# A change to a kernel

A Trainium2 kernel in Tile. Each change is traced through the code before it is run; then its result is given, and at the end why.

## The inputs

From the reference program:

~~~python
D_MODEL = 1024
BATCH = 1
SEQ = 1024
DEPTH = 2
N_MIXERS = 2
N_A_LAYERS = (DEPTH + N_MIXERS - 1) // N_MIXERS
N_B_LAYERS = DEPTH // N_MIXERS
D_FF = 4 * D_MODEL
RMS_EPS = 1e-6
ROPE_THETA = 10000.0
N_MOD = 6
D_RNN = 1280
LRU_BLOCKS = 5
LRU_BLOCK = D_RNN // LRU_BLOCKS
CONV_WIDTH = 4
LRU_C = 8.0
N_HEADS = 16
HEAD_DIM = D_MODEL // N_HEADS
KV_DIM = HEAD_DIM
IDX_HEADS = 8
IDX_DIM = 64
TOPK_MAX = 256
Q_BLOCK = 128
B_WIDTHS = (N_HEADS * HEAD_DIM, KV_DIM, KV_DIM, IDX_HEADS * IDX_DIM, IDX_DIM, IDX_HEADS)
B_IN = sum(B_WIDTHS)
B_SPLITS = tuple(int(v) for v in np.cumsum(B_WIDTHS)[:-1])
kernel_name = "hybrid_rglru_dsa_adaln_trunk"
_drawn_inputs = setup_inputs
def setup_inputs(seed: int = 0) -> dict:
    key = jax.random.key(seed)
    ks = iter(jax.random.split(key, 32))
    f32 = jnp.float32
    def nrm(shape, scale):
        return jax.random.normal(next(ks), shape, f32) * scale
    x = nrm((BATCH, SEQ, D_MODEL), 1.0)
    c = nrm((BATCH, D_MODEL), 1.0)
    norm_mix_g = 1.0 + nrm((DEPTH, D_MODEL), 0.02)
    norm_ffn_g = 1.0 + nrm((DEPTH, D_MODEL), 0.02)
    ada_w = nrm((DEPTH, D_MODEL, N_MOD * D_MODEL), D_MODEL ** -0.5)
    ada_b = nrm((DEPTH, N_MOD * D_MODEL), 0.01)
    a_w_in = nrm((N_A_LAYERS, D_MODEL, 2 * D_RNN), D_MODEL ** -0.5)
    a_conv_w = nrm((N_A_LAYERS, CONV_WIDTH, D_RNN), CONV_WIDTH ** -0.5)
    a_conv_b = nrm((N_A_LAYERS, D_RNN), 0.01)
    a_gate_r_w = nrm((N_A_LAYERS, LRU_BLOCKS, LRU_BLOCK, LRU_BLOCK), LRU_BLOCK ** -0.5)
    a_gate_r_b = nrm((N_A_LAYERS, D_RNN), 0.01)
    a_gate_i_w = nrm((N_A_LAYERS, LRU_BLOCKS, LRU_BLOCK, LRU_BLOCK), LRU_BLOCK ** -0.5)
    a_gate_i_b = nrm((N_A_LAYERS, D_RNN), 0.01)
    a_pow = jax.random.uniform(next(ks), (N_A_LAYERS, D_RNN), f32, 0.9, 0.999)
    s = a_pow ** (1.0 / LRU_C)
    a_lambda = jnp.log(s) - jnp.log1p(-s)
    a_w_out = nrm((N_A_LAYERS, D_RNN, D_MODEL), D_RNN ** -0.5)
    b_w_in = nrm((N_B_LAYERS, D_MODEL, B_IN), D_MODEL ** -0.5)
    b_q_norm_g = 1.0 + nrm((N_B_LAYERS, HEAD_DIM), 0.02)
    b_k_norm_g = 1.0 + nrm((N_B_LAYERS, KV_DIM), 0.02)
    b_w_out = nrm((N_B_LAYERS, N_HEADS * HEAD_DIM, D_MODEL), (N_HEADS * HEAD_DIM) ** -0.5)
    ffn_w1 = nrm((DEPTH, D_MODEL, D_FF), D_MODEL ** -0.5)
    ffn_w2 = nrm((DEPTH, D_FF, D_MODEL), D_FF ** -0.5)
    return {"x": x, "c": c, "norm_mix_g": norm_mix_g, "norm_ffn_g": norm_ffn_g,
            "ada_w": ada_w, "ada_b": ada_b, "a_w_in": a_w_in, "a_conv_w": a_conv_w,
            "a_conv_b": a_conv_b, "a_gate_r_w": a_gate_r_w, "a_gate_r_b": a_gate_r_b,
            "a_gate_i_w": a_gate_i_w, "a_gate_i_b": a_gate_i_b, "a_lambda": a_lambda,
            "a_w_out": a_w_out, "b_w_in": b_w_in, "b_q_norm_g": b_q_norm_g,
            "b_k_norm_g": b_k_norm_g, "b_w_out": b_w_out, "ffn_w1": ffn_w1, "ffn_w2": ffn_w2}
def setup_inputs(seed=0):
    import zlib
    import numpy as np
    out = dict(_drawn_inputs(seed))
    spreads = {}
    factors = {'norm_mix_g': 3.127,
     'norm_ffn_g': 3.694,
     'a_conv_b': 3.728,
     'a_gate_r_b': 8.0,
     'a_gate_i_b': 8.0,
     'b_q_norm_g': 24.32,
     'b_k_norm_g': 29.172}
    for name, (base, spread) in spreads.items():
        noise = np.random.default_rng([zlib.crc32(name.encode()), seed]).standard_normal(out[name].shape)
        drawn = base * np.exp(spread * noise) if base else spread * noise
        out[name] = __import__('jax').numpy.asarray(drawn.astype(out[name].dtype))
    for name, factor in factors.items():
        out[name] = (out[name] * factor).astype(out[name].dtype)
    return out
~~~

## The kernel

This version passes the check below. Parts that the changes do not touch are left out, as marked.

~~~python
from contextlib import ExitStack
import numpy as np
import concourse.bass as bass
import concourse.tile as tile
from concourse import mybir
from concourse.masks import make_identity
FT = mybir.dt.float32
FR = mybir.dt.float32r
BF = mybir.dt.bfloat16
I32 = mybir.dt.int32
AF = mybir.ActivationFunctionType
OP = mybir.AluOpType
# ... lines 13 to 17 left out
P = 128
FF = 4096
# ... lines 20 to 40 left out
class Norm:
# ... lines 42 to 53 left out
    def stat(self, sums=None):
# ... lines 55 to 65 left out
        for c in range(4):
            nc.vector.tensor_scalar(self.dg[:, c * P:(c + 1) * P], T.ident, r2[:, c:c + 1], None, op0=OP.mult)
    def bc(self, keep=None):
        T, nc = self.T, self.T.nc
        ps = T.ps()
        nc.tensor.matmul(ps, T.ones, self.dg, start=True, stop=True)
        if keep is not None:
            self.rstd = keep
            nc.scalar.copy(self.rstd, ps)
# ... lines 75 to 93 left out
class FFN:
    NP = FF // 256
    def __init__(self, T, l, g2, hx, tail=None):
        self.T, self.l, self.g2, self.hx, self.tail = T, l, g2, hx, tail
# ... lines 98 to 109 left out
    def f1(self, p, h, square="dve", mid=None):
        T, nc = self.T, self.T.nc
        pd = T.pd()
        for kt in range(KT):
# ... lines 114 to 116 left out
            for j in range(2):
                s = slice(j * P, (j + 1) * P)
                T.mm3(pd[:, j], (wh[:, kt % 4, s], wl[:, kt % 4, s]), self.hx[h][kt], kt == 0, kt == KT - 1)
        for j in range(2):
            r = T.tmp("r")
# ... lines 122 to 127 left out
            nc.scalar.copy(qh, r)
# ... lines 129 to 131 left out
    def f2(self, ps_, h, load=False):
        for _ in self.f2_steps(ps_, h, load):
            pass
    def f2_steps(self, ps_, h, load=False):
        T, nc = self.T, self.T.nc
        kk = [(p, j) for p in ps_ for j in range(2)]
        for m in range(KT):
            if load and m % 4 == 0:
                for p in ps_:
                    self.load2(p, m // 4)
            ps = T.ps()
            s = slice(m % 4 * P, (m % 4 + 1) * P)
            for k, (p, j) in enumerate(kk):
                wh, wl = self.W2[p, m // 4]
                T.mm3(ps, (wh[:, j, s], wl[:, j, s]), self.H[p, h, j], k == 0, k == len(kk) - 1)
            xt = T.x[h, m]
            nc.vector.scalar_tensor_tensor(xt, ps, self.g2[:, m:m + 1], xt, op0=OP.mult, op1=OP.add)
            if self.tail and ps_[-1] == self.NP - 1:
                self.tail(h, m)
            T.pump(T.npump)
            yield
    def single(self, h, p0=0, p1=NP):
        NP = self.NP
        for p in range(p0, min(p0 + 4, NP)):
            self.load1(p)
            self.f1(p, h, "act")
        for p in range(p0, p1, 2):
            self.f2([p, p + 1], h, load=True)
            for q in (p + 4, p + 5):
                if q < NP:
                    self.load1(q)
                    self.f1(q, h, "act")
# ... lines 164 to 168 left out
class Trunk:
    def __init__(self, ctx, tc, ins, out):
# ... lines 171 to 174 left out
        self.const = ctx.enter_context(tc.tile_pool(name="const", bufs=1))
        self.wp = ctx.enter_context(tc.tile_pool(name="wp", bufs=5))
# ... lines 177 to 185 left out
        self.fill = []
        self.bg, self.rate, self.due = None, 1, 0.0
        self.lo, self.npump = [1], 1
        self.ada_late = []
        self.ident = self.const.tile([P, P], FT, name="ident")
        make_identity(nc, self.ident)
        self.identR = self.const.tile([P, P], FR, name="identR")
        nc.vector.tensor_copy(self.identR, self.ident)
# ... lines 194 to 197 left out
    def banks(self, single):
        self.single = single
# ... lines 200 to 205 left out
    def ps(self):
        return self.psum.tile([P, 512], FT, name=self.nm("ps"), tag="ps", bufs=8 if self.single else 4)
    def pd(self):
        if self.single:
            return Pair(self.ps(), self.ps())
        return self.psum.tile([P, 2, 512], FT, name=self.nm("pd"), tag="pd", bufs=2)
# ... lines 212 to 217 left out
    def tmp(self, s="t"):
        return self.tp.tile([P, HT], FT, name=self.nm(s), tag="t")
# ... lines 220 to 227 left out
    def small(self, shape, tag, bufs=6):
        return self.smp.tile(shape, FT, name=self.nm(tag), tag=tag, bufs=bufs)
    def mix(self, w=1):
        self.due += w * self.rate
        while self.due >= 1 and self.bg is not None:
            self.due -= 1
            if next(self.bg, self) is self:
                self.bg = None
    def finish(self):
        for _ in self.bg or ():
            pass
        self.bg = None
    def pump(self, n=1):
        for _ in range(n):
            if self.fill:
                self.fill.pop(0)()
    def drain(self):
        while self.fill:
            self.fill.pop(0)()
    def weights(self, srcs, shape, key=None):
        nc = self.nc
        if key in self.parts:
            out = []
            for kind, d in zip(("wh", "wl"), self.parts.pop(key)):
                t = self.wp.tile([P] + shape, FR, name=self.nm(kind), tag=kind)
                nc.sync.dma_start(t.bitcast(FT), d)
                out.append(t)
            return tuple(out)
        raw = self.wp.tile([P] + shape, FT, name=self.nm("raw"), tag="raw", bufs=3)
# ... lines 257 to 262 left out
        nc.scalar.copy(wh, raw)
        self.lo.append(self.lo.pop(0))
        eng = nc.gpsimd if self.lo[-1] else nc.vector
        eng.tensor_tensor(wl, raw, wh.bitcast(FT), op=OP.subtract)
        if key is not None:
            self.parts[key] = []
            for w in (wh, wl):
                d = self.dram.tile([P] + shape, FT, name=self.nm("part"))
                nc.sync.dma_start(d, w.bitcast(FT))
                self.parts[key].append(d)
# ... lines 273 to 279 left out
    def params(self):
# ... lines 281 to 292 left out
        ps = self.ps()
        nc.tensor.transpose(ps[:, 0:104], t1[0:104, 0:P], self.ident[0:104, 0:104])
        nc.tensor.transpose(ps[:, 104:216], t2[0:112, 0:P], self.ident[0:112, 0:112])
# ... lines 296 to 337 left out
    def ada_fill(self, chunks):
# ... lines 339 to 343 left out
        self.fill += todo + [lambda: None] * 3 + self.ada_late
        self.ada_late = []
    def ada(self, l, j, gain=None):
        nc = self.nc
        m = self.const.tile([P, KT], FT, name=f"mod{l}{j}")
        self.mod[l, j] = m
# ... lines 350 to 363 left out
        def fin():
            t = self.small([P, KT], "adat")
            for c in range(2):
                ps = self.ps()
                for b in range(4):
                    nc.tensor.transpose(ps[:, b * P:(b + 1) * P], st["acc"][c][:, b * P:(b + 1) * P], self.ident)
# ... lines 370 to 385 left out
    def turn_x(self, h, tk):
        nc = self.nc
        for kt in range(KT):
            ps = self.ps()
            for t in range(4):
                nc.tensor.transpose(ps[:, t * P:(t + 1) * P], tk(t, kt), self.ident)
            self.x[h, kt] = self.tile()
            nc.any.tensor_copy(self.x[h, kt], ps)
    def startup(self, pool, norm, normb):
        nc, V, A = self.nc, self.nc.vector, self.nc.scalar
        A0 = self.mod[0, 1] = self.const.tile([P, KT], FT, name="mod01")
        S0 = self.mod[0, 0] = self.const.tile([P, KT], FT, name="mod00")
# ... lines 398 to 407 left out
        pd = [self.pd(), self.pd()]
        acc = [pd[0][:, 0], pd[0][:, 1], pd[1][:, 0], pd[1][:, 1], self.ps(), self.ps()]
        wt, ad = {}, {}
        def load(kt):
            c0 = kt * P
            a = []
            for k in (0, 4):
# ... lines 415 to 419 left out
                a.append(r)
# ... lines 421 to 436 left out
        def cols(kt):
            ps = self.ps()
            for e in range(2):
                nc.tensor.transpose(ps[:, e * P:(e + 1) * P], sums[kt][:, e * P:(e + 1) * P], self.ident)
# ... lines 441 to 452 left out
        for kt in range(KT):
            h.append(norm.apply1(kt, A0, S0, first=True))
            wh = self.wp.tile([P, 768], FR, name=self.nm("wh"), tag="wh")
            wl = self.wp.tile([P, 768], FR, name=self.nm("wl"), tag="wl")
            A.copy(wh, wt[kt][:, 0:768])
# ... lines 458 to 472 left out
    def mixer0(self, hx, g1, tail, first, plan):
# ... lines 474 to 478 left out
        last = self.const.tile([P, 10], FT, name="hlast")
# ... lines 480 to 482 left out
        def proj(W, h):
            pd = self.pd()
            pss = [pd[:, 0], pd[:, 1]]
            for kt in range(KT):
                wh, wl = W[kt // 4]
                for j in range(2):
                    s = slice(j * P, (j + 1) * P)
                    self.mm3(pss[j], (wh[:, kt % 4, s], wl[:, kt % 4, s]), hx[h][kt], kt == 0, kt == KT - 1)
            return pss
        def conv(u, h, pss=None):
            pss = pss or proj(wcols(u * 256), h)
            for j in range(2):
                f = 2 * u + j
                y = self.tmp("xc")
                A.activation(y, pss[j], AF.Identity, bias=self.convb(f), scale=self.convw(3, f))
                if h == 0:
                    A.copy(halo[:, f], pss[j][:, HT - 3:HT])
# ... lines 500 to 506 left out
                A.copy(yh, y)
# ... lines 508 to 518 left out
        def gate(u, h, pss=None):
            pss = pss or proj(wcols(DR + u * 256), h)
            for j in range(2):
                s = self.tmp("g2")
# ... lines 523 to 527 left out
        def lru(u, h):
            rw = [self.i[n][0, u].rearrange("(k p) c -> p k c", p=P) for n in ("a_gate_r_w", "a_gate_i_w")]
            wh, wl = self.weights([((slice(None), q), rw[q]) for q in range(2)], [2, 2, 256], ("gates", u))
            v = [self.tmp("v"), self.tmp("v")]
            ab = []
            for m in range(2):
# ... lines 534 to 536 left out
                for q, hb in ((0, self.hbr), (1, self.hbi)):
# ... lines 538 to 540 left out
                    t = self.tmp("tg")
                    A.activation(t, ps, AF.Tanh, bias=hb(f), scale=0.5)
                    tt.append(t)
                tr, ti = tt
                a = self.tmp("la")
# ... lines 546 to 550 left out
                ab.append((a, ti))
            for m in range(2):
                A.activation(v[m], v[m], AF.Sqrt, scale=0.25)
            for m in range(2):
# ... lines 555 to 557 left out
                hs = self.tmp("hs")
                V.tensor_tensor_scan(hs, a, b, 0.0 if h == 0 else last[:, f:f + 1], op0=OP.mult, op1=OP.add)
                if h == 0:
                    V.tensor_copy(last[:, f:f + 1], hs[:, HT - 1:HT])
                V.scalar_tensor_tensor(hs, hs, 0.5, gt[u, m], op0=OP.mult, op1=OP.mult)
                yh, yl = self.tileR(), self.tileR()
                A.copy(yh, hs)
# ... lines 565 to 585 left out
        for k, step in enumerate(plan):
            if callable(step):
                step()
            else:
                us = [int(u) for u in step[1:-1]]
                {"c": conv, "g": gate, "l": lru, "o": oproj}[step[0]](us if step[0] == "o" else us[0], int(step[-1]))
                if step == "c40":
                    edges()
            self.pump(2 if k < 3 else 1)
    def l1_consts(self):
# ... lines 596 to 603 left out
        nc.gpsimd.affine_select(cm[:, 128:256], cm[:, 128:256], pattern=[[-1, P]], base=0, channel_multiplier=1,
                                compare_op=OP.is_ge, fill=-NEG)
# ... lines 606 to 637 left out
        def second_half():
            for k in self.K:
                k.append(self.tileR())
# ... lines 641 to 654 left out
    def proj_tok(self, hx, t, W, n):
        ps = self.ps()
        s = slice((t % 4) * P, (t % 4 + 1) * P)
        pe = self.nc.tensor
        for kt in range(KT):
            hh, hl = hx[kt]
# ... lines 661 to 665 left out
            yield
        return ps
    def b_cols(self, pieces):
        n = sum(b - a for a, b in pieces)
        W = []
        for q in range(4):
            srcs, o = [], 0
            for a, b in pieces:
                src = self.i["b_w_in"][0, q * 256:(q + 1) * 256, a:b].rearrange("(k p) c -> p k c", p=P)
                srcs.append(((slice(None), slice(None), slice(o, o + b - a)), src))
                o += b - a
            W.append(self.weights(srcs, [2, n]))
        return W, n
    def rstd_cols(self, ss, n, div):
        V = self.nc.vector
        r, y, t = (self.small([P, n], "rq") for _ in range(3))
# ... lines 682 to 685 left out
        for _ in range(3):
# ... lines 687 to 690 left out
    def split_heads(self, r, nh, parity):
        nc = self.nc
        out = []
        for g in range(nh // 4):
# ... lines 695 to 699 left out
            out.append(z)
        return out
    def turn4(self, z, dst):
        nc = self.nc
        ps = self.ps()
        for b in range(4):
            nc.tensor.transpose(ps.bitcast(FR)[:, b * P:(b + 1) * P], z[:, b * P:(b + 1) * P], self.identR)
        if isinstance(dst, list):
            for b in range(4):
                nc.scalar.copy(dst[b], ps[:, b * P:(b + 1) * P])
        else:
            nc.scalar.copy(dst, ps)
    def kv_steps(self, h, hx):
        nc, V, A, G = self.nc, self.nc.vector, self.nc.scalar, self.nc.gpsimd
        W = []
        def step(t):
            if not W:
                W.extend(self.b_cols([(1024, 1280), (1664, 1736)]))
            ps = yield from self.proj_tok(hx, t, *W)
            A.copy(self.Vt[:, t, 0:64], ps[:, 64:128])
            V.tensor_tensor(self.Vt[:, t, 64:128], ps[:, 64:128], self.Vt[:, t, 0:64].bitcast(FT), op=OP.subtract)
            V.tensor_scalar(self.wi[:, t], ps[:, 320:328], 8.0 ** -0.5 * 0.125, None, op0=OP.mult)
            if t >= 2:
                self.qi[t] = self.tile()
                A.copy(self.qi[t][:, 0:128], ps[:, 128:256])
            kk, k2 = (self.smp.tile([P, 2, 64], FT, name=self.nm("kk"), tag="kk", bufs=3) for _ in range(2))
            A.copy(kk, ps.rearrange("p (a b) -> p a b", a=2)[:, :, 0:64])
            ss = self.small([P, 1], "ss")
            A.activation(k2[:, 0], kk[:, 0], AF.Square, accum_out=ss)
            rs, r = self.small([P, 1], "ss"), self.small([P, 1], "ss")
            V.tensor_scalar(r, ss, 1.0 / 64, EPS, op0=OP.mult, op1=OP.add)
            G.tensor_tensor(rs, r, self.mhalf[:, 0:1], op=OP.pow)
            V.tensor_scalar(kk[:, 0], kk[:, 0], rs, None, op0=OP.mult)
            r = self.rope(kk, self.ktab[0, h][:, t % 4], self.ktab[1, h][:, t % 4], 2)
            z = self.tileR()
            zv = z.rearrange("p (l e u d) -> p l e u d", l=2, e=2, u=2)
            for u in range(2):
                V.tensor_copy(zv[:, 0, :, u], r)
                G.tensor_tensor(zv[:, 1, :, u], r, zv[:, 0, :, u].bitcast(FT), op=OP.subtract)
            dst = [k[t // 4][:, (t % 4) * P:(t % 4 + 1) * P] for k in self.K]
            return [lambda: self.turn4(z, dst)]
        return [lambda t=t: step(t) for t in range(4 * h, 4 * h + 4)]
    def qi_steps(self, h, hx):
        A = self.nc.scalar
        W = []
        def step(t):
            if not W:
                W.extend(self.b_cols([(1280, 1664)]))
            ps = yield from self.proj_tok(hx, t, *W)
            A.copy(self.qi[t][:, 128:512], ps[:, 0:384])
            Ci = self.ktab[0, h][:, t % 4, 1:2].to_broadcast([P, 8, 64])
            Si = self.ktab[1, h][:, t % 4, 1:2].to_broadcast([P, 8, 64])
            r = self.rope(self.qi[t].rearrange("p (n d) -> p n d", d=64), Ci, Si, 8)
            zs = self.split_heads(r, 8, False)
# ... lines 754 to 760 stand in the diff
            ps = [self.ps() for _ in range(4)]
        else:
            ps = [p[:, e] for p in (self.pd(), self.pd()) for e in range(2)]
        for kt in range(KT):
            hh, hl = hx[kt]
            a, b = W[kt // 2][0][:, kt % 2], W[kt // 2][1][:, kt % 2]
            for t in range(4):
                s = slice(t * P, (t + 1) * P)
                pe.matmul(ps[t], hh[:, s], a, start=kt == 0, stop=False)
                pe.matmul(ps[t], hh[:, s], b, start=False, stop=False)
                pe.matmul(ps[t], hl[:, s], a, start=False, stop=kt == KT - 1)
            yield
        ss = self.small([P, 32], "ssq", 2)
        q = []
        for t in range(4):
            q.append(self.tmp("q").rearrange("p (n d) -> p n d", d=64))
            A.copy(q[t].rearrange("p n d -> p (n d)"), ps[t])
        yield
        for t in range(4):
            q2 = self.tile()
            A.activation(q2, q[t].rearrange("p n d -> p (n d)"), AF.Square)
            V.tensor_reduce(ss[:, 8 * t:8 * t + 8], q2.rearrange("p (n d) -> p n d", d=64), axis=AX.X, op=OP.add)
        rs = self.rstd_cols(ss, 32, 64)
        for t in range(4):
            T = 4 * h + t
            rt = rs[:, 8 * t:8 * t + 8].rearrange("p (n o) -> p n o", o=1).to_broadcast([P, 8, 64])
            V.tensor_tensor(q[t], q[t], rt, op=OP.mult)
            r = self.rope(q[t], self.qtab[0][:, T:T + 1].to_broadcast([P, 8, 64]),
                          self.qtab[1][:, T:T + 1].to_broadcast([P, 8, 64]), 8)
            zs = self.split_heads(r, 8, True)
            for p in range(2):
                self.qT[T, g, p] = self.tileR()
# ... lines 793 to 799 stand in the diff
        L = (t + 1) * P
        def step(hd):
            if hd == 0:
                self.sc[t] = self.scp.tile([P, L], FT, name=f"sc{t}")
            sc = self.sc[t]
            q = self.qiT[t][hd // 4][:, (hd % 4) * P:(hd % 4 + 1) * P]
            pd = [self.ps()] if L <= 512 else self.pd()
            w = self.wi[:, t, hd:hd + 1]
            for c in range((L + 511) // 512):
                n = min(512, L - c * 512)
                ps = pd[c][:, 0:n] if L <= 512 else pd[:, c][:, 0:n]
                nc.tensor.matmul(ps, q, self.K[1][c][:, 0:n], start=True, stop=False)
                nc.tensor.matmul(ps, q, self.K[3][c][:, 0:n], start=False, stop=True)
                s = sc[:, c * 512:c * 512 + n]
                if hd == 0:
                    V.tensor_scalar(s, ps, 0.0, w, op0=OP.max, op1=OP.mult)
                else:
                    r = self.tmp("ir")
                    A.activation(r[:, 0:n], ps, AF.Relu)
                    V.scalar_tensor_tensor(s, r[:, 0:n], w, s, op0=OP.mult, op1=OP.add)
            if hd == 7:
                nc.gpsimd.affine_select(sc[:, t * P:L], sc[:, t * P:L], pattern=[[-1, P]], base=0,
                                        channel_multiplier=1, compare_op=OP.is_ge, fill=DEAD)
        return [lambda hd=hd: step(hd) for hd in range(8)]
    def topk_steps(self, t):
        nc, V, A = self.nc, self.nc.vector, self.nc.scalar
        sc = self.sc[t]
        L = (t + 1) * P
        self.mask[t] = sc
        few = float(2 * TOPK - L)
        st = {}
        def col(tag, dt=I32):
            return self.smp.tile([P, 1], dt, name=self.nm(tag), tag=tag,
# ... lines 833 to 860 left out
            V.scalar_tensor_tensor(sf, cr.bitcast(FT), 0.0, s.bitcast(FT), op0=OP.is_gt, op1=OP.mult)
            V.tensor_tensor(s, sf.bitcast(I32), T, op=OP.bitwise_xor)
            st["T"], st["d"] = T, s
        def pick():
            T, n, m, v = st["T"], col("tn", FT), col("tl"), col("tv")
            V.tensor_scalar(self.wide()[:, 0:L], sc, T.bitcast(FT), None, op0=OP.is_gt, op1=OP.add, accum_out=n)
            st["m"] = col("tf", FT)
            V.tensor_scalar(st["m"], n, float(TOPK), -1.0, op0=OP.is_ge, op1=OP.mult)
            V.tensor_scalar(m, n, float(TOPK), -1.0, op0=OP.is_ge, op1=OP.mult)
            V.tensor_tensor(m, st["d"], m, op=OP.bitwise_and)
            V.tensor_tensor(v, m, T, op=OP.bitwise_xor)
            st["v"], st["n"] = v.bitcast(FT), n
        def ties():
            n, e = st["n"], col("tf", FT)
            eq, run = st["eq"], st["run"] = self.wide()[:, 0:L], self.wide()[:, 0:L]
            V.tensor_scalar(eq, sc, st["v"], None, op0=OP.is_equal, op1=OP.add, accum_out=e)
            V.tensor_scalar(n, n, float(-TOPK), None, op0=OP.add)
            V.scalar_tensor_tensor(n, e, st["m"], n, op0=OP.mult, op1=OP.add)
            V.tensor_tensor_scan(run, self.ones[:, 0:1].to_broadcast([P, L]), eq, n, op0=OP.mult, op1=OP.add)
            V.scalar_tensor_tensor(eq, run, 0.0, eq, op0=OP.is_gt, op1=OP.mult)
        def fin():
            eq, run = st["eq"], st["run"]
            V.tensor_scalar(run, sc, st["v"], BIG, op0=OP.is_lt, op1=OP.mult)
            V.scalar_tensor_tensor(sc, eq, BIG, run, op0=OP.mult, op1=OP.add)
        return [first] + [lambda b=b: bit(b) for b in range(30, -1, -1)] + [above, pick, ties, fin]
    def attention(self, h, before=None):
        nc, V, A, G, pe = self.nc, self.nc.vector, self.nc.scalar, self.nc.gpsimd, self.nc.tensor
        units = [(t, g, p) for g in range(2) for t in range(4 * h, 4 * h + 4) for p in range(2)]
        O = {}
        self.OT = [(self.tileR(), self.tileR()) for _ in range(KT)]
        st = {}
        wide = h == 1
        self.nsl = 0
# ... lines 894 to 899 stand in the diff
            mk = self.mask[t]
# ... lines 901 to 907 stand in the diff
            pd = self.pd()
            mn = self.small([P, step], "mn")
            sl = []
            for e in range(step):
                i = i0 + e
                q = self.qT[u][:, i * P:(i + 1) * P]
                ps = pd[:, e] if not wide else pd.rearrange("p a b -> p (a b)")
                for c0 in range(0, L, 512):
                    n = min(512, L - c0)
                    pe.matmul(ps[:, c0:c0 + n], q, self.K[0][c0 // 512][:, 0:n], start=True, stop=False)
                    pe.matmul(ps[:, c0:c0 + n], q, self.K[2][c0 // 512][:, 0:n], start=False, stop=True)
                if wide:
                    s = self.wp.tile([P, S], FT, name=self.nm("s"), tag=("wh", "wl", "wh", "wl", "raw")[self.nsl % 5],
                                     bufs=(5, 5, 5, 5, 3)[self.nsl % 5])
                    self.nsl += 1
                else:
                    n = min(4 // (t + 1), 4)
                    if i % n == 0:
                        st[u, "s"] = self.tmp("s")
                    s = st[u, "s"][:, (i % n) * L:(i % n + 1) * L]
                V.tensor_tensor_reduce(s[:, 0:L], ps[:, 0:L], mk[:, 0:L], 1.0, -3 * NEG, OP.add, OP.min,
                                       mn[:, e:e + 1])
                sl.append(s)
                st[u, i] = s
            z = self.small([P, step], "sm")
            for e in range(step):
                A.activation(sl[e][:, 0:L], sl[e][:, 0:L], AF.Exp, scale=-1.0, bias=mn[:, e:e + 1],
                             accum_out=z[:, e:e + 1])
            r = self.small([P, step], "rr")
            V.reciprocal(r, z)
            for e in range(step):
                G.tensor_scalar(sl[e][:, 0:L], sl[e][:, 0:L], r[:, e:e + 1], None, op0=OP.mult)
        def turn(u, kt):
            ps = self.ps()
            for i in range(4):
                pe.transpose(ps[:, i * P:(i + 1) * P], st[u, i][:, kt * P:(kt + 1) * P], self.ident)
            ph, pl = self.np.tile([P, HT], FR, name=self.nm("nl"), tag="nl", bufs=4), self.tmpR("pl")
            A.copy(ph, ps)
            V.tensor_tensor(pl, ps, ph.bitcast(FT), op=OP.subtract)
            st[u, "p", kt] = (ph, pl)
        def pv(u, kt):
# ... lines 949 to 952 left out
            ph, pl = st.pop((u, "p", kt))
            pe.matmul(ps, self.Vt[:, kt], ph, start=kt == 0, stop=False)
            pe.matmul(ps, self.Vt[:, kt], pl, start=False, stop=kt == t)
            if kt < t:
                return
            if p == 0:
                O[t, g] = self.tile()
            o = O[t, g]
            a, b = (slice(0, 64), slice(64, 128)) if p == 0 else (slice(64, 128), slice(0, 64))
            A.copy(o[a], ps[b])
            V.tensor_tensor(o[a], ps[a], o[a], op=OP.add)
            if p == 1:
                s = slice((t % 4) * P, (t % 4 + 1) * P)
                for i in range(4):
                    oh, ol = self.OT[4 * g + i]
                    A.copy(oh[:, s], o[:, i * P:(i + 1) * P])
                    G.tensor_tensor(ol[:, s], o[:, i * P:(i + 1) * P], oh[:, s].bitcast(FT), op=OP.subtract)
        def cost(u):
            return 4 if wide or u[0] >= 2 else u[0] + 1
        done, live, self.units = 0, 0.0, 0
        pvq = []
        for k, u in enumerate(units):
            nk = u[0] + 1
            for kt in range(nk):
                want = 4 * k + 4 * kt / nk + 9 if wide else len(heads) * step
                while done * step < want and done < len(heads) and live + cost(heads[done][0]) * step / 4 <= slots:
                    live += cost(heads[done][0]) * step / 4
                    qk(*heads[done])
                    done += 1
                    self.mix(step / 2)
                turn(u, kt)
                self.mix()
                pvq.append((u, kt))
                if len(pvq) > 2:
                    pv(*pvq.pop(0))
# ... lines 988 to 993 stand in the diff
    def out_weights(self, g, ch):
        return [self.weights(self.i["b_w_out"][0, q * 256:(q + 1) * 256, ch * 512:(ch + 1) * 512]
                             .rearrange("(k p) c -> p k c", p=P), [2, 512]) for q in (2 * g, 2 * g + 1)]
    def proj_out(self, h, g1, g, tail=None):
        for ch in range(2):
            W = self.out_weights(g, ch)
            for mi in range(4):
                m = 4 * ch + mi
                ps = self.ps()
                s = slice(mi * P, (mi + 1) * P)
                for k in range(4):
                    wh, wl = W[k // 2]
                    self.mm3(ps, (wh[:, k % 2, s], wl[:, k % 2, s]), self.OT[4 * g + k], k == 0, k == 3)
                    yield
                xt = self.x[h, m]
                self.nc.vector.scalar_tensor_tensor(xt, ps, g1[:, m:m + 1], xt, op0=OP.mult, op1=OP.add)
                if tail:
                    tail(h, m)
    def spill(self, h, m):
        if (h, m) not in self.xd:
            self.xd[h, m] = self.dram.tile([P, HT], FT, name=f"xd{h}{m}")
        self.nc.sync.dma_start(self.xd[h, m], self.x[h, m])
    def reload(self, h):
# ... lines 1017 to 1035 stand in the diff
        N = {}
        hm, hf = {}, {}
        def pool(st, name, bufs):
            return st.enter_context(tc.tile_pool(name=name, bufs=bufs))
        def sqs(key):
            def tail(h, m):
                if m == 0:
                    N[key, h] = Norm(self, h)
                N[key, h].sq(m)
            return tail
        turns = []
        def steps(fs, lag=2):
            run(feed(fs, lag))
        def run(gen):
            for _ in gen:
                pass
        def feed(fs, lag=2):
            for f in fs:
                turns.append((yield from f()))
                while len(turns) > lag:
                    turn_next()
                yield
        def turn_next():
            for g in turns.pop(0):
                g()
# ... lines 1061 to 1067 stand in the diff
            sq1(h, m)
            self.spill(h, m)
        self.layer = 0
        N["m0", 0], N["m0", 1] = Norm(self, 0), Norm(self, 1)
        with ExitStack() as st:
            hm[0], first = self.startup(pool(st, "start", 9), N["m0", 0], N["m0", 1])
        F = FFN(self, 0, None, hf)
        with ExitStack() as st:
            self.tp = pool(st, "tmp0", 19)
            self.lru_params()
            macs, fin = self.ada(0, 2)
            self.fill += macs + [fin]
            self.ada_fill([(0, 4, self.gffn(0)), (0, 3), (0, 5)])
            self.pump(4)
            def nB():
                N["m0", 1].bc()
                hm[1] = N["m0", 1].apply(mod[0, 1], mod[0, 0])
            def nA():
                N["f0", 0].bc()
                hf[0] = N["f0", 0].apply(mod[0, 4], mod[0, 3])
            def f1(p):
                self.drain()
                F.load1(p)
                F.f1(p, 0)
            def f1b():
                def bcB():
                    N["f0", 1].bc()
                    hf[1] = N["f0", 1].apply(mod[0, 4], mod[0, 3])
                F.load1(1)
                F.f1(1, 0, mid={4: lambda: N["f0", 1].stat(), 6: bcB})
            plan = ["g10", "l00", "l10", "c20", "g20", "o010", "l20",
                    "c30", "g30", "l30", nB, "c40", "g40", "o230", "l40",
                    "c01", "g01", "o40", "l01", "c11", "g11", "l11", "c21", "g21", "o011", "l21",
                    lambda: N["f0", 0].stat(), "c31", "g31", "c41", "l31", "g41", "o231", "l41", nA,
                    lambda: f1(0), "o41", f1b]
            self.mixer0(hm, lambda: mod[0, 2], sqs("f0"), first, plan)
            self.drain()
            F.g2, F.tail = mod[0, 5], tail
            self.ada_fill([(1, 1, self.gmix(1)), (1, 0), (1, 2), (1, 4, self.gffn(1)), (1, 3), (1, 5)])
            F.load2(0, 0), F.load2(0, 1)
            F.f1(0, 1), F.f1(1, 1)
            for p in range(NJ):
                if p:
                    F.load2(p, 0), F.load2(p, 1)
                for h in range(2):
                    F.f2([p], h)
                if p + 2 < NJ:
                    F.load1(p + 2)
                    F.f1(p + 2, 0), F.f1(p + 2, 1)
            self.drain()
            F.twice = range(NJ, F.NP)
            F.single(0, NJ)
        self.layer = 1
        l1 = self.ctx.enter_context(ExitStack())
        self.l1p = pool(l1, "l1", 1)
        self.scp = self.l1p
        with ExitStack() as st:
            self.tp = pool(st, "tmpt", 12)
            self.hidpool = self.tp
            self.qi, self.qiT, self.qT, self.sc = {}, {}, {}, {}
            hm[0] = []
            def start():
                N["m1", 0].bc()
                hm[0] += N["m1", 0].apply(mod[1, 1], mod[1, 0])
                self.l1_consts()
            def idx(t):
                flush()
                for f in self.idx_steps(t):
                    f()
                self.fill += self.topk_steps(t)
            N["m1", 0].stat()
            self.npump = 2
            F.load1(NJ)
            F.f1(NJ, 1)
# ... lines 1142 to 1148 stand in the diff
                    F.f1(p + 1, 1)
                F.load2(p, 0), F.load2(p, 1)
                F.f2([p], 1)
                if blocks:
                    blocks.pop(0)()
            self.hidpool = None
# ... lines 1155 to 1161 stand in the diff
            for k in range(KT):
                hm[1].append(N["m1", 1].apply1(k, mod[1, 1], mod[1, 0]))
                next(q1)
            run(q1)
            self.drain()
            def background():
                self.second_half()
                yield from feed(self.kv_steps(1, hm[1]), 2)
                yield from feed(self.qi_steps(1, hm[1]), 2)
                self.reload(0)
                while self.units < 8 + 1:
                    yield
                yield from self.proj_out(0, mod[1, 2], 0)
            self.banks(True)
            self.bg, self.rate = background(), 1
            self.attention(0)
            self.finish()
            flush()
        with ExitStack() as st:
            self.scp = pool(st, "sc", 1)
            self.tp = pool(st, "tmp1", 5)
            self.lo = [0]
            heads = []
            for t in (4, 5):
                heads += self.idx_steps(t) + [lambda t=t: self.fill.extend(self.topk_steps(t))]
            for k, _ in enumerate(self.proj_out(0, mod[1, 2], 1, sqs("f1"))):
                if k % 2 and heads:
                    heads.pop(0)()
# ... lines 1190 to 1208 stand in the diff
                while len(self.fill) > 36 * (7 - t):
# ... lines 1210 to 1228 stand in the diff
    return (np.concatenate([c, c], axis=1).astype(np.float32),
            np.concatenate([-s, s], axis=1).astype(np.float32))
def build(nc, aps, out):
    with tile.TileContext(nc) as tc:
        with ExitStack() as ctx:
            Trunk(ctx, tc, aps, out).run()
def kernel(**inputs):
    import concourse.bacc as _bacc
    from concourse.bass_utils import run_bass_kernel_spmd as _run
    nc = _bacc.Bacc("TRN2", target_bir_lowering=False, num_devices=1, dynamic_dma_scratch_size=1024)
    cos, sin = _rope_tables()
    arrays, aps = {}, {}
    for name in INS + ["rope_c", "rope_s"]:
        a = np.ascontiguousarray({"rope_c": cos, "rope_s": sin}[name] if name.startswith("rope") else inputs[name])
        arrays[f"in_{name}_dram"] = a
        aps[name] = nc.dram_tensor(f"in_{name}_dram", a.shape, mybir.dt.from_np(a.dtype), kind="ExternalInput").ap()
    out = nc.dram_tensor("out_0_dram", (1, S, D), FT, kind="ExternalOutput").ap()
    build(nc, aps, out)
    r = _run(nc, [arrays], core_ids=[0])
    return r.results[0]["out_0_dram"]
~~~

## The check

Each version is built for the chip and then run in the instruction-level simulator with its race detector on. The run must end, and the outputs must be finite and agree with the reference within bounds. A version can fail by a data race, a semaphore race, a deadlock, NaN or inf, wrong values, a read of memory that it has not written, or a refusal by the build. The simulator fills memory that was never written with NaN and refuses most reads of bytes that still belong to an earlier tile. Tile gives a tile its slot at its first write; tiles of one tag take their slots in the order in which the code first writes them, while other ready work may be reordered; a deadlock over slots is found when the kernel is built.

## Change 1, to the kernel above

~~~diff
--- before.py
+++ after.py
@@ -754,7 +754,7 @@
             self.qiT[t] = [self.tileR(), self.tileR()]
             return [lambda z=z, d=d: self.turn4(z, d) for z, d in zip(zs, self.qiT[t])]
         return [lambda t=t: step(t) for t in range(max(2, 4 * h), 4 * h + 4)]
-    def q_group(self, h, g, hx):
+    def q_group(self, h, g, hx, turns):
         nc, V, A, pe = self.nc, self.nc.vector, self.nc.scalar, self.nc.tensor
         W, _ = self.b_cols([(512 * g, 512 * g + 512)])
         if g == 0:
@@ -793,7 +793,7 @@
             def turn(p, T=T, zs=zs):
                 self.turn4(zs[p], self.qT[T, g, p])
                 self.turned.add((T, g, p))
-            self.turns.append([lambda p=p, turn=turn: turn(p) for p in range(2)])
+            turns.append([lambda p=p, turn=turn: turn(p) for p in range(2)])
             yield
     def idx_steps(self, t):
         nc, V, A = self.nc, self.nc.vector, self.nc.scalar
@@ -894,6 +894,9 @@
         slots = 13 if wide else 8
         step = 1 if wide else 2
         heads = [(u, i) for u in units for i in range(0, 4, step)]
+        def late():
+            for f in self.late_turns.pop(0):
+                f()
         def qk(u, i0):
             t, g, p = u
             L = (t + 1) * P
@@ -901,7 +904,9 @@
             if i0 == 0 and before:
                 before(u)
             while u not in self.turned:
-                if self.turns:
+                if g and self.late_turns:
+                    late()
+                elif self.turns:
                     self.turn_next()
                 else:
                     self.mix()
@@ -988,6 +993,8 @@
                     self.mix()
             live -= cost(u)
             self.units = k + 1
+            if k and self.late_turns:
+                late()
             self.pump()
         while pvq:
             pv(*pvq.pop(0))
@@ -1017,19 +1024,17 @@
         for m in range(KT):
             self.x[h, m] = self.tile()
             self.nc.sync.dma_start(self.x[h, m], self.xd[h, m])
-    def store(self, h):
+    def store(self, h, c):
         nc = self.nc
-        for t in range(4):
-            for c in range(2):
-                ps = self.ps()
-                for b in range(4):
-                    nc.tensor.transpose(ps[:, b * P:(b + 1) * P], self.x[h, 4 * c + b][:, t * P:(t + 1) * P],
-                                        self.ident)
-                o = self.tmp("o")
-                (nc.scalar.copy if (t + c) % 2 else nc.vector.tensor_copy)(o, ps)
-                r = h * 4 + t
-                (nc.scalar if h == 0 else nc.sync).dma_start(
-                    self.out[0, r * P:(r + 1) * P, c * 512:(c + 1) * 512], o)
+        def step(t):
+            ps = self.ps()
+            for b in range(4):
+                nc.tensor.transpose(ps[:, b * P:(b + 1) * P], self.x[h, 4 * c + b][:, t * P:(t + 1) * P], self.ident)
+            o = self.tmp("o")
+            (nc.scalar.copy if (t + c) % 2 else nc.vector.tensor_copy)(o, ps)
+            r = h * 4 + t
+            (nc.scalar if h == 0 else nc.sync).dma_start(self.out[0, r * P:(r + 1) * P, c * 512:(c + 1) * 512], o)
+        return [lambda t=t: step(t) for t in range(4)]
     def run(self):
         tc = self.tc
         mod = self.mod = {}
@@ -1061,7 +1066,7 @@
         def flush():
             while turns:
                 turn_next()
-        self.turns, self.turn_next, self.turned = turns, turn_next, set()
+        self.turns, self.turn_next, self.turned, self.late_turns = turns, turn_next, set(), []
         NJ = 8
         sq1 = sqs("m1")
         def tail(h, m):
@@ -1142,7 +1147,7 @@
             start()
             blocks = [lambda: (steps(self.kv_steps(0, hm[0]), 4), steps(self.qi_steps(0, hm[0]), 4)),
                       lambda: (idx(2), idx(3)), lambda: None, lambda: None, lambda: None,
-                      lambda: (flush(), run(self.q_group(0, 0, hm[0])))]
+                      lambda: (flush(), run(self.q_group(0, 0, hm[0], turns)))]
             for p in range(NJ, F.NP):
                 if p + 1 < F.NP:
                     F.load1(p + 1)
@@ -1155,7 +1160,7 @@
             N["m1", 1].stat()
             flush()
             self.lo = [1, 1, 0]
-            q1 = self.q_group(0, 1, hm[0])
+            q1 = self.q_group(0, 1, hm[0], self.late_turns)
             hm[1] = []
             next(q1)
             N["m1", 1].bc(keep=self.rstd_b)
@@ -1190,19 +1195,25 @@
                     self.pump()
             while heads:
                 heads.pop(0)()
+            heads = self.idx_steps(6) + self.idx_steps(7)
+            def some(n):
+                for _ in range(n):
+                    heads.pop(0)()
+            some(4)
             N["f1", 0].stat()
+            some(4)
             N["f1", 0].bc()
             hf[0] = N["f1", 0].apply(mod[1, 4], mod[1, 3])
-            for t in (6, 7):
-                self.fill += self.idx_steps(t) + [lambda t=t: self.fill.extend(self.topk_steps(t))]
+            some(3)
+            self.fill += heads + self.topk_steps(6) + self.topk_steps(7)
             self.lo, self.npump = [1, 1, 0], 2
             F = FFN(self, 1, mod[1, 5], hf)
             F.single(0, 0, F.NP - 2)
             self.reload(1)
             hm[2] = N["m1", 1].apply(mod[1, 1], mod[1, 0])
             self.lo = [1, 0]
-            run(self.q_group(1, 0, hm[2]))
-            run(self.q_group(1, 1, hm[2]))
+            run(self.q_group(1, 0, hm[2], turns))
+            run(self.q_group(1, 1, hm[2], self.late_turns))
             self.lo = [1]
             def before(u):
                 t = u[0]
@@ -1210,19 +1221,39 @@
                     self.pump()
             for p in (F.NP - 2, F.NP - 1):
                 F.load2(p, 0), F.load2(p, 1)
-            self.bg, self.rate = F.f2_steps([F.NP - 2, F.NP - 1], 0), 0.8
+            f2 = F.f2_steps([F.NP - 2, F.NP - 1], 0)
+            for _ in range(3):
+                next(f2)
+            def background():
+                yield from f2
+                while self.units < 8 + 1:
+                    yield
+                self.reload(1)
+                self.rate = 0.45
+                yield from self.proj_out(1, mod[1, 2], 0)
+            self.bg, self.rate = background(), 0.8
             self.banks(False)
             self.attention(1, before)
             self.finish()
-            self.reload(1)
-            run(self.proj_out(1, mod[1, 2], 0))
             run(self.proj_out(1, mod[1, 2], 1, sqs("f1")))
+            out0 = self.store(0, 0)
+            out0 += self.store(0, 1)
+            for f in out0[:3]:
+                f()
             N["f1", 1].stat()
+            for f in out0[3:6]:
+                f()
             N["f1", 1].bc()
             hf[1] = N["f1", 1].apply(mod[1, 4], mod[1, 3])
-            self.store(0)
-            FFN(self, 1, mod[1, 5], hf).single(1)
-            self.store(1)
+            for f in out0[6:]:
+                f()
+            early = self.store(1, 0)
+            def last(h, m):
+                if m >= 4:
+                    early.pop(0)()
+            FFN(self, 1, mod[1, 5], hf, last).single(1)
+            for f in self.store(1, 1):
+                f()
 def _rope_tables():
     ang = np.arange(S, dtype=np.float32)[:, None] * np.asarray(ROPE_INV, dtype=np.float32)[None, :]
     c, s = np.cos(ang.astype(np.float64)), np.sin(ang.astype(np.float64))
~~~

### Trace

1. Hunks in order.
- `q_group` takes a list `turns` and appends its deferred `turn4` closures there. This touches `qT`, `zs` (tileR) and tag "ps".
- `attention` gains `late()`, called from the `qk` wait loop when `g` is nonzero and after each unit `k>=1`.
- `store(h, c)` returns four closures. This touches "ps", tag "t" and `out`.
- `late_turns = []`; the g=1 calls of `q_group` use it.
- `idx_steps(6)+idx_steps(7)` are partly run early; `topk_steps(6/7)` are now built eagerly.
- Three `next(f2)` run before `banks(False)`; `reload(1)` and `proj_out(1, g=0)` move into the background of `attention(1)`.
- Stores are interleaved with the norm and with the tail of the last FFN.

2. Eager `topk_steps`. Does `self.sc[7]` exist when `topk_steps(7)` is called? `topk_steps` is an ordinary function that ends in `return [first] + ...`, not a generator. Its body runs at the call, and its second line is `sc = self.sc[t]`. The writer is the step inside `idx_steps`: `if hd == 0: self.sc[t] = self.scp.tile(...)`. `idx_steps(t)` itself only builds eight lambdas.

3. The pops by count. `heads` holds 16 entries: indices 0–7 are t=6, hd 0–7, and indices 8–15 are t=7, hd 0–7.
- `some(4)` runs t=6, hd 0–3, and creates `sc[6]`.
- The second `some(4)` runs t=6, hd 4–7, including the `affine_select`.
- `some(3)` runs t=7, hd 0–2, and creates `sc[7]`.

Five entries remain, t=7 hd 3–7. Both keys exist, so no KeyError arises. The `sc` captured is the tile that later steps fetch through `self.sc[t]`.

4. Fill order and the `before` threshold. `first + 31 bits + above, pick, ties, fin` gives 36 entries, matching `36 * (7 - t)`. The fill becomes leftovers of topk 4/5, five idx-7 steps, topk6 (36), topk7 (36). The thresholds are 108 for t=4, 72 for t=5, 36 for t=6 and 0 for t=7. At 72 or fewer entries everything up to the idx-7 steps is done; at 36 or fewer topk6 is done. Topk 4 and 5 were extended in the `heads` loop, which `while heads` empties first, so they lie ahead of the new entries. For t=4, 108 or fewer entries alone allows 77 new entries plus up to 31 earlier ones. Those 31 are the tail of topk5, so topk4 is finished. The five idx-7 steps precede topk7, so `sc[7]` is complete before it is read.

5. PSUM mode for early idx steps. L=896 and L=1024 use `self.pd()`. Here `banks(True)` is still in force, so `pd` is a `Pair`, indexed `pd[:, c]` exactly as for t=4,5 (L=640, 768) in the same region. Each step allocates two of eight "ps" slots and evacuates them within the step, so nothing is held across `stat()` or `bc()`.

6. Late turns, attention(0). Units are ordered with g outermost: k=0–7 are g=0 and k=8–15 are g=1. `late_turns` holds four entries, T=0..3, each with two turns. `late()` fires after k=1, 2, 3, 4. With `wide` false, `want = len(heads)*step`, so `qk` looks ahead up to `slots` 8. If a g=1 unit is reached earlier, `if g and self.late_turns: late()` pops in T order until `u in self.turned`. A g=0 unit is never in `late_turns`; those were emptied by `flush()` after `N["m1", 1].stat()`. The loop ends in both cases, and `qT[T,1,p]` is written by `turn4` before `qk` reads it.

7. Slot pressure from the deferral. Each T holds two `zs` tiles until turned. Previously `qk` popped `turns` only on demand, so the g=1 entries stayed until a g=1 unit or a background `turn_next`. In attention(0) the background `feed(..., 2)` used to drain them early. Now they wait until k=1–4 while the kv/qi `z` tiles and 8 of the 16 `OT` tiles are allocated. `qT[T,g,p]` takes its slot at the first write, so later turning delays that allocation equally: 8 `zs` are held against 8 `qT` not yet taken. The pool behind `tileR` and its `bufs` are left out, so the total cannot be formed.

8. Late turns, attention(1). Before the change, g=1 entries queued behind g=0 entries in `turns` and were popped on demand. Now they pop from k=1, which is no later than before. `late_turns` was emptied in attention(0), so no stale closure remains.

9. Three `next(f2)` before `banks(False)`. Each step allocates `ps`, accumulates, evacuates into `x[0,m]` and yields, so no PSUM tile spans the bank switch. `W2` for p=14,15 is loaded just above. Five steps remain, which is fewer "wh"/"wl" holds during attention than the earlier eight.

10. Background `proj_out(1, 0)`. It starts when `self.units >= 9`, so k=8 is complete. `self.units` was reset to 0 by `attention`. At most two `pvq` entries are pending, and they belong to unit 8 (t=4, nk=5). Every g=0 `pv` has therefore been traced, including the `OT[0..3]` writes at p==1. `reload(1)` brings fresh `x[1,m]` from `xd`, which is written by `spill`. Residual additions keep the order g=0 then g=1, because `finish()` precedes `proj_out(..., 1, ...)`.

11. Can the weight tags starve? Scores use "wh", "wl" (5 each) and "raw" (3), 13 slots in total, equal to `slots = 13`. `out_weights` takes 2 "wh", 2 "wl" and passing "raw" slots. `proj_out` has 32 yields, one per k. `mix` runs roughly once per kt plus 0.5 per `qk`, at rate 0.45, so each ch's weights live about 35 mix units, around 4–5 units. Live scores are bounded by `want`: `done < 4k + 4kt/nk + 9`. At k≥9 this is at most 13 heads from unit k onward, reaching 12–13 late in a unit. Unit k's scores free at its last `turn`. At most 12 heads are live before the last kt, about 5 "wh". With 2 held by weights, 7 exceeds 5, and a `qk` must wait for a release.

12. Does that wait close a cycle? The release comes from the last `turn` of unit k, traced later on PE. The `s` write is on VectorE, while the `pl` subtract of later turns is also VectorE. Tile keeps first-write order within a tag and may reorder other ready work, so unit k's turns can proceed and free four slots. The weights' consumers need only `OT` and "ps". "ps" has four slots: `pv` accumulator, `turn`, and one `proj_out` held over four yields. All have independent releases, so no cycle is shown. The f2 weights already overlap the scores in the same tags.

13. Stores. `x[0,*]` is final after `finish()` drains f2, and `store(0,c)` covers rows 0–511 in both column halves. In `single(1)`, `tail` fires only when `ps_[-1] == NP-1`. Values m=4..7 pop exactly four `early` steps, which read `x[1,0..3]`, already updated at m=0..3. `store(1,1)` follows. Late-bound `self.x[1,...]` is the reloaded tile. `tmp("o")` is released by its DMA, and each output block is written once.

14. Weighing. No certain fault appears in the printed lines. The riskiest new access is `proj_out(1, 0)` reading `OT[0..3]` in the background, closed by `while self.units < 8 + 1`. The residual risk is a slot deadlock on "wh"/"wl"/"raw" (steps 11–12) or on the unseen tile pool (step 7), with build space second. A pass is forecast.

Verdict before the run: it passes the check (chance of passing: 57 in 100).

### Result

The version deadlocked.

~~~text
DeadlockException: Deadlock detected!
Tile raw4517_18818 (needed by I-18819, InstDMACopy from kernel.py::260) is waiting for a slot of tag 'raw' of pool 'wp' (bufs=3); all of that tag's slots are held by s4385_18380, s4449_18578, s4499_18759.
Tile pd4543_18914 (needed by I-18916, InstMatmult from kernel.py::922) is waiting for a slot of tag 'pd' of pool 'psum3944' (bufs=2); all of that tag's slots are held by pd4524_18836, pd4535_18877.
If the tiles on a line above must be live at the same time, raise bufs= for their tag or give some of them another tag.
  line 1277, in kernel: build(nc, aps, out)
  line 1263, in build: with tile.TileContext(nc) as tc:
~~~

## Trying a fix

`raw4517`, filled by the DMA in `weights`, wants one of three "raw" slots, all held by wide scores `s4385`, `s4449`, `s4499`. `pd4524` and `pd4535` fill "pd", so `pd4543` waits. Step 12 of the trace missed the order of tag "ps". The change runs `proj_out(1, mod[1, 2], 0)` inside `attention(1)`. There `out_weights` and the first `mm3` are traced in one step. That matmul's "ps" needs the weights, and later `turn` tiles cannot be written before it. Those turns alone free the scores. Later scores also queue behind the weights in "wh" and "wl". A repair must trace enough turns between weights and first matmul. Up to 13 scores are live; two finished units leave five, or two "wh", two "wl" and one "raw". Waiting in `proj_out` covers both `ch`.

~~~diff
--- before.py
+++ after.py
@@ -1005,4 +1005,7 @@
         for ch in range(2):
             W = self.out_weights(g, ch)
+            n = min(self.units + 2, 16)
+            while h and self.units < n:
+                yield
             for mi in range(4):
                 m = 4 * ch + mi
~~~

The scores of the current and the next unit are traced before the weights, so their turns can free the slots before the projection's "ps" comes up. The bound 16 lets `finish()` end, since `units` stops there; the later g=1 call does not wait. Two "wh" and two "wl" stay held longer, but three of each remain for scores. The early `reload(1)` tiles or a "ps" shortage could still show as a second fault, so a pass is likely but not sure. Chance of passing: 77 in 100.

The patched version passed the check.

The run confirms that the wait in `proj_out` removes the deadlock and that no second fault follows in the check; the patched version was not run on a chip. The patch cures the fault and keeps `proj_out(1, mod[1, 2], 0)` in the background. It gives up some overlap of projection and attention. The wait at `ch == 0`, where at most two "raw" slots hold scores, was not tested alone and may add more order than needed. The fix text's "A repair must trace enough turns between weights and first matmul" is too strict: the original order, with `proj_out` after `finish()`, also avoids the deadlock.

## Why change 1 failed

Tile first-writes the tiles of one tag in code order; this is a rule of Tile that the message does not state. It applies to "ps" as well as to the weight tags. By the printed counts, the load that meets three live "raw" scores is the one for `ch == 1`, in unit 11. The original kernel ran `proj_out` after `finish()`, when every `turn` was already traced.

On a chip. The build stops while the instructions are being ordered, so no program exists and nothing reaches a chip.

The trace in hindsight. Step 12 went wrong: "All have independent releases, so no cycle is shown." It cited first-write order within a tag but never applied it to "ps". Its remark that the f2 weights "already overlap the scores" does not carry over, because `load2` runs before `attention`, when no score holds a slot.

Step 11 listed "raw" with 3 slots but counted live holders only for "wh", never for "raw". Its "once per kt" is false: the diff's context line `self.mix()` follows `pv(*pvq.pop(0))`, which makes two per `kt` once `pvq` is filled. So 35 mix units span about 2.6 units, not 4–5. That recount puts the `ch == 1` load in unit 11, with heads 44, 49 and 54 live in "raw".

Step 9's "fewer" holds is false at the start of attention: after three `next(f2)` the step m=3 still reads `W2[p, 0]`, so no weight pair is free yet. This did not cause the failure, since the patched version has the same three steps.

The other slot risk named in step 14, step 7's deferred `zs` tiles, also stands in the patched version and did not stop it.

To carry over. When a background generator loads into a pool tag that foreground tiles also hold, count the live holders of each tag at the exact trace point of every load. If a tag is full, check whether the releasing instruction first-writes a tile (here "ps") that is ordered behind the load's consumer.
